# A change to a kernel

A Trainium2 kernel in Tile. Each change is traced through the code before it is run; then its result is given, and at the end why.

## The inputs

From the reference program:

~~~python
D_MODEL = 1024
BATCH = 1
SEQ = 512
DEPTH = 2
MLA_HEADS = 8
MLA_NOPE = 64
MLA_ROPE = 32
MLA_V = 64
Q_LORA = 384
KV_LORA = 256
ROPE_BASE = 10000.0
DSA_HEADS = 8
DSA_DIM = 64
IDX_HEADS = 8
IDX_DIM = 32
TOPK_MAX = 256
D_MIX = MLA_HEADS * MLA_V + DSA_HEADS * DSA_DIM
N_EXPERTS = 16
N_GROUPS = 4
EXPERTS_PER_GROUP = N_EXPERTS // N_GROUPS
TOP_K_EXPERTS = 2
GROUP_SCORE_K = 2
D_FF_EXPERT = 512
ALPHA = (2.0 * DEPTH) ** 0.25
BETA = (8.0 * DEPTH) ** -0.25
Q_BLOCK = 128
LN_EPS = 1e-5
RMS_EPS = 1e-6
SPLIT_SIZES = (Q_LORA, KV_LORA, MLA_ROPE, DSA_HEADS * DSA_DIM, DSA_DIM, DSA_DIM,
               IDX_HEADS * IDX_DIM, IDX_DIM, IDX_HEADS)
SPLIT_POINTS = tuple(int(v) for v in np.cumsum(SPLIT_SIZES)[:-1])
IN_COLS = int(sum(SPLIT_SIZES))
DSA_V_START = int(sum(SPLIT_SIZES[:5]))
kernel_name = 'hybrid_mla_dsa_grouped_moe_deepnorm'
_drawn_inputs = setup_inputs
def setup_inputs(seed: int = 0) -> dict:
    key = jax.random.key(seed)
    ks = jax.random.split(key, 20)
    f32 = jnp.float32
    nrm = lambda k, shape, s: jax.random.normal(k, shape, f32) * s
    col_scale = np.ones((IN_COLS,), np.float32)
    col_scale[DSA_V_START:DSA_V_START + DSA_DIM] = BETA
    w_in = nrm(ks[1], (DEPTH, D_MODEL, IN_COLS), D_MODEL ** -0.5) * jnp.asarray(col_scale)
    return {
        'x': jax.random.normal(ks[0], (BATCH, SEQ, D_MODEL), f32),
        'w_in': w_in,
        'q_norm_g': 1.0 + nrm(ks[2], (DEPTH, Q_LORA), 0.02),
        'w_q_up': nrm(ks[3], (DEPTH, Q_LORA, MLA_HEADS * (MLA_NOPE + MLA_ROPE)), Q_LORA ** -0.5),
        'kv_norm_g': 1.0 + nrm(ks[4], (DEPTH, KV_LORA), 0.02),
        'w_uk': nrm(ks[5], (DEPTH, KV_LORA, MLA_HEADS * MLA_NOPE), KV_LORA ** -0.5),
        'w_uv': nrm(ks[6], (DEPTH, KV_LORA, MLA_HEADS * MLA_V), BETA * KV_LORA ** -0.5),
        'w_o': nrm(ks[7], (DEPTH, D_MIX, D_MODEL), BETA * D_MIX ** -0.5),
        'ln1_g': 1.0 + nrm(ks[8], (DEPTH, D_MODEL), 0.02),
        'ln1_b': nrm(ks[9], (DEPTH, D_MODEL), 0.02),
        'router_w': nrm(ks[10], (D_MODEL, N_EXPERTS), D_MODEL ** -0.5),
        'router_bias': nrm(ks[11], (N_EXPERTS,), 0.01),
        'w_gate': nrm(ks[12], (DEPTH, N_EXPERTS, D_MODEL, D_FF_EXPERT), BETA * D_MODEL ** -0.5),
        'w_up': nrm(ks[13], (DEPTH, N_EXPERTS, D_MODEL, D_FF_EXPERT), BETA * D_MODEL ** -0.5),
        'w_down': nrm(ks[14], (DEPTH, N_EXPERTS, D_FF_EXPERT, D_MODEL), BETA * D_FF_EXPERT ** -0.5),
        'ln2_g': 1.0 + nrm(ks[15], (DEPTH, D_MODEL), 0.02),
        'ln2_b': nrm(ks[16], (DEPTH, D_MODEL), 0.02),
    }
def setup_inputs(seed=0):
    import zlib
    import numpy as np
    out = dict(_drawn_inputs(seed))
    spreads = {}
    factors = {'q_norm_g': 8.0, 'kv_norm_g': 8.0, 'router_bias': 3.895}
    for name, (base, spread) in spreads.items():
        noise = np.random.default_rng([zlib.crc32(name.encode()), seed]).standard_normal(out[name].shape)
        drawn = base * np.exp(spread * noise) if base else spread * noise
        out[name] = __import__('jax').numpy.asarray(drawn.astype(out[name].dtype))
    for name, factor in factors.items():
        out[name] = (out[name] * factor).astype(out[name].dtype)
    return out
~~~

## The kernel

This version passes the check below. Parts that the changes do not touch are left out, as marked.

~~~python
import numpy as np
from contextlib import ExitStack
import concourse.bass as bass
import concourse.tile as tile
from concourse import mybir
from concourse._compat import with_exitstack
F32 = mybir.dt.float32
BF = mybir.dt.bfloat16
F16 = mybir.dt.float16
F32R = mybir.dt.float32r
I32 = mybir.dt.int32
AF = mybir.ActivationFunctionType
OP = mybir.AluOpType
AX = mybir.AxisListType
L, T, D = 2, 512, 1024
NT = T // 128
NE, FF = 16, 512
ALPHA = (2.0 * L) ** 0.25
CAP = 128
BIG = 1e30
NU4, NX1, NU5, NBIG, NHL = 9, 4, 3, 12, 4
POOL_EVERY = 4
LOWER = 1500
NJ = 3
LATE = NE - NJ
QAT = 0
LAG = 2
AHEAD = 5
HEADS = "m0 m1d0 m2d1 m3d2 d3"
SC_MLA = 96.0 ** -0.5
SC_IDX = 32.0 ** -0.5
SC_IW = 8.0 ** -0.5
T_S, T_IQ, T_DKV, T_KVA, T_QA, T_DQ = 0, 1, 3, 4, 6, 9
N_COLT = 13
_C = {}
# ... lines 36 to 40 left out
NCONST = _off
NKEEP = _C["rkr"][0]
def make_rows():
    t = np.arange(128)[:, None] + 128 * np.arange(NT)[None, :]
    rows = np.stack([t - 1024, 2 * t - 1024], axis=1)[..., None].repeat(NE, -1).reshape(128, 2 * NT * NE)
    return np.concatenate([rows, np.broadcast_to(np.arange(128)[None, :] + 1, (128, 128))], axis=1)
def make_consts():
    c = np.zeros((128, NCONST), np.float32)
    def put(name, a):
        o, w = _C[name]
        c[:, o:o + w] = a
# ... lines 52 to 59 left out
    put("gw", np.broadcast_to(np.tile(4.0 - np.arange(4), 4)[None], (128, 16)))
# ... lines 61 to 63 left out
def make_angles():
    half = 16
    inv = (np.float32(10000.0) ** (-np.arange(half, dtype=np.float32) / np.float32(half))).astype(np.float32)
    ang = (np.arange(T, dtype=np.float32)[None, :] * inv[:, None]).astype(np.float32)
    cos = np.cos(ang).astype(np.float32)
    sin = np.sin(ang).astype(np.float32)
    cos2 = np.concatenate([cos, cos])
    sin2 = np.concatenate([-sin, sin])
    base = np.arange(128)[:, None] - (np.arange(512)[None, :] - 384)
    parts = (np.concatenate([cos2, sin2, cos2, sin2]), np.where(base >= 0, 0.0, BIG).astype(mybir.dt.np(BF)),
             base.astype(np.float16))
    return np.concatenate([np.ascontiguousarray(a).view(np.float32) for a in parts], axis=1)
@with_exitstack
def block_kernel(ctx, tc, xT0, x0, win, wqk, wuv, wo, gvec, lnp, rw, rb, wgu, wdn, consts, angles, stripd, rowsd, out):
    nc = tc.nc
    PS = bass.MemoryType.PSUM
    cst = ctx.enter_context(tc.tile_pool(name="cst", bufs=1))
    big = ctx.enter_context(tc.tile_pool(name="big", bufs=NBIG))
    hlp = ctx.enter_context(tc.tile_pool(name="hlp", bufs=NHL))
    sl = ctx.enter_context(tc.tile_pool(name="sl", bufs=1))
    sm = ctx.enter_context(tc.tile_pool(name="sm", bufs=2))
    psp = ctx.enter_context(tc.tile_pool(name="psp", bufs=1, space=PS))
    drm = ctx.enter_context(tc.tile_pool(name="drm", bufs=1, space=bass.MemoryType.DRAM))
    cn = cst.tile([128, NKEEP], F32, name="cn")
    strip = cst.tile([128, 256], BF, name="strip")
    gv = cst.tile([128, L, 21], F32, name="gv")
    rwt = cst.tile([128, 8, NE], F32, name="rwt")
    rbt = cst.tile([128, NE], F32, name="rbt")
    rvs = cst.tile([128, 2 * NT * NE + 128], F16, name="rvs")
    rv = rvs[:, :2 * NT * NE].rearrange("p (c m) -> p c m", c=2)
    slot = rvs[:, 2 * NT * NE:]
    def C(name, a=0, b=None):
        o, w = _C[name]
        return cn[:, o + a:o + (w if b is None else b)]
    ident = C("id")
    def load_consts():
        nc.sync.dma_start(gv, gvec)
        nc.sync.dma_start(cn, consts[:, :NKEEP])
        nc.sync.dma_start(strip, stripd)
        nc.sync.dma_start(rwt, rw)
        nc.sync.dma_start(rvs, rowsd)
        nc.sync.dma_start(rbt, bass.AP(tensor=rb.tensor, offset=rb.offset, ap=[[0, 128], [1, NE]]))
        nc.vector.tensor_scalar(rbt, rbt, 0.5, None, op0=OP.add)
    def u4(name, dt=F32):
        return sl.tile([128, 1024], dt, name=name, tag="u4", bufs=NU4)
    def x4(name, dt=F32):
        return sl.tile([128, 1024], dt, name=name, tag="x4", bufs=NX1)
    def u4p(name, dt=F32):
        t = u4(name, dt)
        return t[:, :512], t[:, 512:]
    def x4p(name, dt=F32):
        t = x4(name, dt)
        return t[:, :512], t[:, 512:]
    def u5(name):
        return sl.tile([128, 1280], F32, name=name, tag="u5", bufs=NU5)
    def h2(name, dt=F32):
        return sl.tile([128, 512], dt, name=name, tag="h2", bufs=2)
    def ps(tag):
        return psp.tile([128, 512], F32, name=tag, bufs={"mm": 4, "tr": 2, "pv": 2}[tag])
    def bigt(dt=F32):
        return big.tile([128, 2048], dt, name="big")
    nlo = [0]
    def split(hi, lo, src, eng=None):
        i = nc.scalar.copy(hi, src).ins
        (eng or nc.vector).tensor_sub(lo, src, hi.bitcast(F32))
        return i
    def copy_rows(out, src):
        nc.sync.dma_start(out.bitcast(F32), src.bitcast(F32))
    def granule(raw, g, eng=None, tile=None):
        if eng is None:
            nlo[0] += 1
            eng = nc.gpsimd if nlo[0] % POOL_EVERY == 0 else nc.vector
        t = hlp.tile([128, 2, 1024], F32R, name="hl") if tile is None else tile
        split(t[:, 0], t[:, 1], raw[:, g * 1024:(g + 1) * 1024], eng)
        return t[:, 0], t[:, 1]
    mhalf = cst.tile([128, 8], F32, name="mhalf")
    nc.vector.memset(mhalf, -0.5)
    def rsqrt(v, n, tag):
        y = sm.tile([128, n], F32, name=tag + "y")
        return y, nc.gpsimd.tensor_tensor(y, v, mhalf[:, :n], op=OP.pow).ins
    def transpose4(src, c0, tag="tr"):
        p = ps(tag)
        for k in range(4):
            last_T[0] = nc.tensor.transpose(p[:, k * 128:(k + 1) * 128], src[:, c0 + k * 128:c0 + (k + 1) * 128],
                                            ident).ins
        return p
    last_T = [None]
    def warm(n, tile, after):
        with tc.issue_after(after):
            for _ in range(2 * n):
                after = nc.tensor.matmul(tile[:, :256], strip[:, :128], strip, start=True, stop=True).ins
        return after
    last_load, last_mask = [None], [None]
    def ln_param(l, k, r):
        with tc.issue_after(last_load[0]):
            t, a = u4("lnp"), lnp[l, k]
            last_load[0] = nc.sync.dma_start(t, bass.AP(tensor=a.tensor, offset=a.offset, ap=[[0, 128], [1, D]])).ins
            r.append(t)
    xdr = [drm.tile([T, D], F32, name=f"xdr{l}") for l in range(L)]
    ydr = [drm.tile([2 * T, D], F32, name=f"ydr{l}") for l in range(L)]
    iqd = drm.tile([2, 2, 128, 384], F32, name="iqd")
    x1d = drm.tile([T, D], F32, name="x1d")
    def mm3(p, wh, wl, xh, xl, first, last):
        n = len(wh)
        for k in range(n):
            nc.tensor.matmul(p, wh[k], xh[k], start=(first and k == 0), stop=False)
            nc.tensor.matmul(p, wh[k], xl[k], start=False, stop=False)
        for k in range(n):
            nc.tensor.matmul(p, wl[k], xh[k], start=False, stop=(last and k == n - 1))
    def load_win(l, s, wraw):
        w = bigt()
        n = min(2, N_COLT - 2 * s) * 1024
        last_load[0] = nc.sync.dma_start(w[:, :n], win[l, :, 2 * s * 1024:2 * s * 1024 + n]).ins
        wraw[s] = w
    def attention(l, xh, xl, wraw, first, rest, x_dram):
        xh, xl = ([t.rearrange("p (k t) -> p k t", k=4) for t in x] for x in (xh, xl))
        def raw(s):
            for i in range(s + 1):
                if i not in wraw:
                    load_win(l, i, wraw)
            return wraw[s]
# ... lines 185 to 202 left out
        def weights(ct, eng=None):
            w = granule(raw(ct // 2), ct % 2, eng or (nc.gpsimd if ct >= 3 else None))
            if ct + AHEAD < N_COLT:
                raw((ct + AHEAD) // 2)
            return w
        def project(p, w, ts, jj=(0, 1, 2), end=2):
            for j in jj:
                for k in range(8):
                    x = (xl if j == 2 else xh)[k // 4][:, k % 4, ts]
                    nc.tensor.matmul(p[:, ts], w[j == 1][:, k * 128:(k + 1) * 128], x, start=(j + k == 0),
                                     stop=(j == end and k == 7))
        ke, ko = x4p("ke")
        at = u4("at")
# ... lines 216 to 225 left out
        S, SR = u4p("S")
# ... lines 227 to 253 left out
        dvt = sm.tile([128, NT, 128], F16, name="oh").rearrange("p a b -> p (a b)").bitcast(F32).rearrange("p (a b) -> p a b", a=NT)
        iwt = sm.tile([128, NT, 8], F32, name="iwt", bufs=1)
# ... lines 256 to 260 left out
        DD3 = sm.tile([128, 128], F32, name="dd3", bufs=1)
        DD = [[C("d0")], [DDt[:, 0:256]], [DDt[:, 256:640]], [DDt[:, 640:1024], DD3]]
        kvg = u4p("kvg")
        sqk = u4p("sqk")
        def latents(i):
            p = proj(T_KVA + i)
            nc.scalar.activation(kvg[i], p, AF.Copy, scale=gv[:, l, 3 + i:4 + i])
            nc.scalar.activation(sqk[i], p, AF.Square)
        KVA_AT = ((1,0), (3,0))
        for i in range(1, NT):
# ... lines 271 to 293 left out
            for _ in range(16):
                m8 = sm.tile([128, 8], F32, name="m8")
# ... lines 296 to 329 left out
        for i in range(4):
# ... lines 331 to 339 left out
            if i == 0:
                p = ps("pv")
# ... lines 342 to 346 left out
                ms = sm.tile([128, 8], F32, name="ms")
# ... lines 348 to 354 left out
                    p = ps("pv")
# ... lines 356 to 382 left out
        def wq(h, k):
            j = 3 * h + k
            if j // 8 == len(wqu):
                wqu.append(granule(wqs[(j // 8 + 1) // 2], (j // 8 + 1) % 2, nc.gpsimd))
            return [t[:, j % 8 * 128:(j % 8 + 1) * 128] for t in wqu[j // 8]]
        ch, cl = ([bigt(F32R).rearrange("p (k t) -> p k t", k=8) for _ in range(2)] for _ in range(2))
        pta, ptb = bigt(), bigt()
        PTS = [[(pta, 0), (pta, 512), (pta, 896), (pta, 1152)],
# ... lines 391 to 393 left out
        PO = [0, 128, 384, 768]
        def softmax_T(score, mask):
# ... lines 396 to 398 left out
            mn = sm.tile([128, NT], F32, name="mn")
            su = sm.tile([128, NT], F32, name="su")
            P = u5("P")
# ... lines 402 to 409 left out
            rc = sm.tile([128, NT], F32, name="rc")
# ... lines 411 to 416 left out
                p = ps("tr")
# ... lines 418 to 422 left out
        def pv(*heads):
            for kb in range(NT):
                for n, (p, (pt, _), val, s, _) in enumerate(heads):
                    i = nc.tensor.matmul(p[s * 64:(s + 1) * 64, kb * 128:], val(kb), pt[kb],
                                         start=(kb == 0), stop=(kb == NT - 1), skip_group_check=True).ins
                    if n == 0:
                        tc.add_manual_dep(i, heads[1][1][1][kb].name,
# ... lines 430 to 437 left out
        def queries(hp):
            qs[hp] = u4p("q")
            for s in range(2):
                p = ps("mm")
                mm3(p, *zip(*(wq(2 * hp + s, k) for k in range(3))), *zip(*qg), True, True)
                nc.vector.tensor_mul(qs[hp][s], p, cto if s else cte)
# ... lines 444 to 449 left out
            po = ps("pv")
# ... lines 451 to 454 left out
                def score(p, i, n):
                    nc.tensor.matmul(p[:, :n], q[:, i * 128:(i + 1) * 128], kk[:, :n], start=True, stop=True)
# ... lines 457 to 459 left out
            po = ps("pv")
            for s in order:
                h = 2 * hp + s
                def score(p, i, n):
                    q = dqs[hp // 2][:, hp % 2 * 2 + s, i * 128:(i + 1) * 128]
                    n = max(n, 256)
                    nc.tensor.matmul(p[:, :n], q, kh[:, :n], start=True, stop=False)
                    nc.tensor.matmul(p[:, :n], q, kl[:, :n], start=False, stop=True)
# ... lines 468 to 507 left out
        for j in range(2):
            nc.gpsimd.tensor_tensor(wgb[:, :, j, :], rwt,
                                    gv[:, l, 5 + 8 * j:13 + 8 * j][:, :, None].to_broadcast([128, 8, NE]), op=OP.mult)
        p = ps("pv")
        for k in range(8):
            nc.tensor.matmul(p[:, :2 * NE], C("ones"), wgb[:, k], start=(k == 0), stop=(k == 7))
        c01 = sm.tile([128, 2 * NE], F32, name="c01", bufs=1)
        nc.scalar.copy(c01, p[:, :2 * NE])
        R = route_tiles()
        lg = sm.tile([128, NT * NE], F32, name="lg", bufs=1)
        zs = [u4("z") for _ in range(NT)]
        for t in range(2):
            nc.sync.dma_start(zs[t], x_dram[t * 128:(t + 1) * 128, :])
        pre = {("gu", 0): load_gu(l, 0), "x1": []}
        gr, pp = {}, {}
        def mix(t, k, ii=(0, 1)):
            if k == 0:
                pp[t] = [ps("mm"), ps("mm")]
            if t % 2 == 0:
                gr[t // 2, k] = granule(wos[k // 2], k % 2)
            wh, wl = gr[t // 2, k]
            xa, xb = (x[t // 2][:, k, t % 2 * 128:(t % 2 + 1) * 128] for x in (ch, cl))
            for x, w, first, last in ((xa, wh, k == 0, False), (xa, wl, False, False), (xb, wh, False, k == 7)):
                for i in ii:
                    R["pe"] = nc.tensor.matmul(pp[t][i], x, w[:, i * 512:(i + 1) * 512], start=first, stop=last).ins
        xts, pls, sums = {}, {}, {}
        def residual(t, i):
            if i == 0:
                xts[t], pls[t], sums[t] = u4p("xt"), ps("pv"), sm.tile([128, 2, 6], F32, name="lns")
            zi = zs[t][:, i * 512:(i + 1) * 512]
            nc.vector.scalar_tensor_tensor(zi, zi, ALPHA, pp[t][i], op0=OP.mult, op1=OP.add)
            nc.vector.bn_stats(sums[t][:, i], zi)
        def turn(t, i):
            nc.scalar.copy(xts[t][i], transpose4(zs[t], 512 * i))
        def logits(t, i):
            for k in range(4 * i, 4 * i + 4):
                R["pe"] = nc.tensor.matmul(pls[t][:, :NE], xts[t][i][:, (k % 4) * 128:(k % 4 + 1) * 128],
                                           wgb[:, k, 0, :], start=(k == 0), stop=(k == 7)).ins
        def half(t, i):
            residual(t, i)
            turn(t, i)
            logits(t, i)
        mvs, rss = {}, {}
        def moments(t):
            mv = mvs[t] = sm.tile([128, 2], F32, name="lnm")
            nc.vector.bn_aggr(mv, sums[t].rearrange("p a b -> p (a b)"))
            v = sm.tile([128, 1], F32, name="lnv")
            i = nc.vector.tensor_scalar(v, mv[:, 1:2], 1e-5, None, op0=OP.add).ins
            rss[t], _ = rsqrt(v, 1, "ln")
            return i
        def centre(t):
            x1 = x4("x1")
            pre["x1"].append(x1)
            nc.vector.scalar_tensor_tensor(x1, zs[t], mvs[t][:, 0:1], g, op0=OP.subtract, op1=OP.mult)
        def scores(t):
            lt, m = lg[:, t * NE:(t + 1) * NE], mvs[t][:, 0:1]
            nc.vector.scalar_tensor_tensor(lt, c01[:, :NE], m, pls[t][:, :NE], op0=OP.mult, op1=OP.subtract)
            return nc.vector.scalar_tensor_tensor(lt, lt, rss[t], c01[:, NE:], op0=OP.mult, op1=OP.subtract).ins
        def scaled(t, a, b_):
            c = slice(a * 512, b_ * 512)
            x1 = pre["x1"][t]
            nc.vector.scalar_tensor_tensor(x1[:, c], x1[:, c], rss[t], b[:, c], op0=OP.mult, op1=OP.add)
            if b_ == 2:
                (nc.sync if t == NT - 1 else nc.scalar).dma_start(xdr[l][t * 128:(t + 1) * 128, :], x1)
        def norm(t):
            with tc.issue_after(moments(t)):
                centre(t)
                i = scores(t)
            with tc.issue_after(i):
                scaled(t, 0, 2)
        def places(t):
            if t == 0:
                pre["oh"] = h2("oh0")
            nc.vector.tensor_scalar(pre["oh"][:, t * 128:(t + 1) * 128], slot, R["pos"][:, t * NE:t * NE + 1], None,
                                    op0=OP.is_equal)
        def gather(t, i):
            for k in range(4):
                nc.tensor.matmul(pre["xT"][i][:, k * 128:(k + 1) * 128],
                                 pre["x1"][t][:, i * 512 + k * 128:i * 512 + (k + 1) * 128],
                                 pre["oh"][:, t * 128:(t + 1) * 128], start=(t == 0 and k == 0),
                                 stop=(t == NT - 1 and k == 3), skip_group_check=True)
        pre["g0"] = []
        def first(k, tile=None):
            pre["g0"].append(granule(pre["gu", 0][k // 2], k % 2, nc.vector, tile))
        for s in range(16):
            if s >= LAG:
                t, k = 2 * ((s - LAG) // 8) + 1, (s - LAG) % 8
                mix(t, k)
                if t == 1 and k == 7:
                    half(1, 0)
                    half(1, 1)
                    norm(1)
                    nc.sync.dma_start(zs[3], x_dram[3 * 128:, :])
                    pre["gu", 1] = load_gu(l, 1)
                    pre["xg"] = xg_tile(), xg_tile()
                    route(R, lg, 0, 2)
                    places(0)
                    places(1)
            t, k = 2 * (s // 8), s % 8
            mix(t, k)
            if k == 7 and t == 0:
                half(0, 0)
                half(0, 1)
                norm(0)
                nc.sync.dma_start(zs[2], x_dram[2 * 128:3 * 128, :])
        pre["wd", 0] = load_wd(l, 0)
        for k in range(2):
            first(k, bigt(F32R).rearrange("p (a b) -> p a b", a=2))
        half(2, 0)
        half(2, 1)
        E = mybir.EngineType
        with tc.manual_schedule(engines={E.DVE, E.Activation, E.PE}):
            moments(2)
            centre(2)
            for i in range(2):
                for k in range(8 - LAG, 8):
                    mix(3, k, (i,))
                if i == 0:
                    residual(3, 0)
                    scores(2)
                    scaled(2, 0, 1)
            pre["xT"] = ps("mm"), ps("mm")
            turn(3, 0)
            residual(3, 1)
            R["warm"] = ps("tr")
            warm(2, R["warm"], last_T[0])
            moments(3)
            turn(3, 1)
            logits(3, 0)
            centre(3)
            gather(0, 0)
            logits(3, 1)
            scores(3)
            first(2)
            scaled(2, 1, 2)
            gather(0, 1)
            gather(1, 0)
            gather(1, 1)
            route(R, lg, 2, 4, lambda: (warm(2, R["warm"], R["pe"]), scaled(3, 0, 1)))
            places(2)
            places(3)
            route_count(R)
            scaled(3, 1, 2)
            gather(2, 0)
            gather(3, 0)
            gather(2, 1)
            gather(3, 1)
        return R, pre
    def xg_tile():
        t = u5("xg")[:, :D]
        with tc.issue_after(last_mask[0].ins):
            nc.gpsimd.memset(t, 0.0)
        return t
    def load_gu(l, e, part=None, after=None):
        ws = []
        for k in range(4) if part is None else (part,):
            w = bigt()
            i = nc.sync.dma_start(w, wgu[l, e, :, 2048 * k:2048 * (k + 1)]).ins
            if after is not None:
                tc.add_manual_dep(i, after.name, mybir.DependencyInfo(mybir.DependencyClass.Sync,
                                                                      mybir.DependencyReason.DATA),
                                  reason="small transfers first")
            ws.append(w)
        return ws if part is None else ws[0]
    def load_wd(l, e):
        ws = []
        for k in range(2):
            w = bigt()
            last_load[0] = nc.sync.dma_start(w, wdn[l, e, :, 2048 * k:2048 * (k + 1)]).ins
            ws.append(w)
        return ws
    def route_tiles():
        W = NT * NE
        R = {n: sm.tile([128, W], F32, name="r_" + n, bufs=1) for n in ("pos", "gm")}
        R["a2"] = sm.tile([128, W], F16, name="r_a2", bufs=1)
        R["sel"] = sm.tile([128, W], BF, name="r_sel", bufs=1)
        R["gates"] = sm.tile([128, 2 * NT], F32, name="r_gates", bufs=1)
        R["cmi"] = sm.tile([128, 1], I32, name="r_cmi", bufs=1)
        R["rv"] = sm.tile([128, NT * NE, 2], F16, name="r_rv", bufs=1)
# ... lines 687 to 691 left out
    def route(R, lg, ta, tb, while_placing=lambda: None):
        n = tb - ta
        W = n * NE
        cs = slice(ta * NE, tb * NE)
        def st(m=W):
            t = R["scr"][:, R["o"]:R["o"] + m]
            R["o"] += m
            return t
        def tok(t):
            return t.rearrange("p (t e) -> p t e", t=n)
        def v4(t):
            return t.rearrange("p (g a b) -> p g a b", a=4, b=4)
        def v16(t):
            return t.rearrange("p (g a) -> p g a", a=16)
        G = 4 * n
        gm = R["gm"][:, cs]
        sel = R["sel"][:, cs]
        bia = st()
        nc.scalar.activation(gm, lg[:, cs], AF.Tanh, scale=-0.5)
        nc.vector.scalar_tensor_tensor(tok(bia), tok(gm), 0.5, rbt[:, None, :].to_broadcast([128, n, NE]),
                                       op0=OP.mult, op1=OP.add)
        b4 = bia.rearrange("p (g j) -> p g j", j=4)
        pr = st(G * 6).rearrange("p (g j) -> p g j", j=6)
        nc.vector.tensor_add(pr[:, :, 0:3], b4[:, :, 0:3], b4[:, :, 1:4])
        nc.vector.tensor_add(pr[:, :, 3:5], b4[:, :, 0:2], b4[:, :, 2:4])
        nc.vector.tensor_add(pr[:, :, 5:6], b4[:, :, 0:1], b4[:, :, 3:4])
        gs = st(G)
        nc.vector.reduce_max(gs, pr, axis=AX.X)
        gs4 = gs.rearrange("p (t g) -> p t g", t=n)
        mx = st(n)
        nc.vector.reduce_max(mx, gs4, axis=AX.X)
        ge = st(G)
        ge4 = ge.rearrange("p (t g) -> p t g", t=n)
        nc.vector.tensor_tensor(ge4, gs4, mx[:, :, None].to_broadcast([128, n, 4]), op=OP.is_equal)
        nc.vector.tensor_mul(ge, ge, C("gw", 0, G))
        nc.vector.reduce_max(mx, ge4, axis=AX.X)
        nc.vector.tensor_tensor(ge4, ge4, mx[:, :, None].to_broadcast([128, n, 4]), op=OP.is_equal)
        t1, t2 = st(4 * W), st(4 * W)
        lt = C("lt")[:, None, :].to_broadcast([128, G, 16])
        bj = b4[:, :, :, None].to_broadcast([128, G, 4, 4])
        bi = b4[:, :, None, :].to_broadcast([128, G, 4, 4])
        nc.vector.tensor_tensor(v4(t1), bi, bj, op=OP.is_ge)
        nc.vector.tensor_tensor(v4(t2), bi, bj, op=OP.is_gt)
        nc.vector.tensor_mul(v16(t1), v16(t1), lt)
        nc.vector.tensor_max(t1, t1, t2)
        rk = st()
        nc.vector.reduce_sum(rk, t1.rearrange("p (a b) -> p a b", b=4), axis=AX.X)
        nc.vector.scalar_tensor_tensor(sel.rearrange("p (g j) -> p g j", j=4), rk.rearrange("p (g j) -> p g j", j=4),
                                       1.5, ge[:, :, None].to_broadcast([128, G, 4]), op0=OP.is_lt, op1=OP.mult)
        pc = ps("pv")
        for t in range(ta, tb):
            o = (t - ta) * NE
            for u in range(t + 1):
                R["pe"] = nc.tensor.matmul(pc[:, o:o + NE], strip[:, 128:256] if u < t else strip[:, 0:128],
                                           R["sel"][:, u * NE:(u + 1) * NE], start=(u == 0), stop=(u == t)).ins
        while_placing()
        nc.vector.tensor_mul(R["pos"][:, cs], pc[:, :W], sel)
        R["t1"] = t1
    def route_count(R):
        cm = sm.tile([128, 2], F32, name="cs")
        nc.vector.reduce_max(cm[:, 0:1], R["pos"], axis=AX.X)
        pm = ps("tr")
        nc.tensor.transpose(pm[0:1, 0:128], cm[:, 0:1], ident)
        nc.vector.reduce_max(cm[0:1, 1:2], pm[0:1, 0:128], axis=AX.X)
        nc.vector.tensor_copy(R["cmi"][0:1], cm[0:1, 1:2])
    def second(a2, t1, sel):
        s4 = sel.rearrange("p (g j) -> p g j", j=4)
        nc.vector.tensor_tensor(t1.rearrange("p (g a b) -> p g a b", a=4, b=4),
                                s4[:, :, None, :].to_broadcast([128, 16, 4, 4]),
                                s4[:, :, :, None].to_broadcast([128, 16, 4, 4]), op=OP.mult)
        t16 = t1.rearrange("p (g a) -> p g a", a=16)
        nc.vector.tensor_mul(t16, t16, C("lt")[:, None, :].to_broadcast([128, 16, 16]))
        with nc.allow_low_precision(reason="a count up to 4"):
            nc.vector.reduce_sum(a2, t1.rearrange("p (a b) -> p a b", b=4), axis=AX.X)
    def route_rest(R):
        W = NT * NE
        sel, gm, a2 = R["sel"], R["gm"], R["a2"]
        scr = u4("route2")
        t1, ws = scr[:, :4 * W], scr[:, 4 * W:4 * W + NT]
        def tok(t):
            return t.rearrange("p (t e) -> p t e", t=NT)
        second(a2, t1, sel)
        nc.vector.tensor_add(R["rv"][:, :, 1], rv[:, 1], a2)
        nc.vector.tensor_scalar(gm, gm, 0.5, 0.5, op0=OP.mult, op1=OP.add)
        nc.vector.tensor_mul(gm, gm, sel)
        nc.vector.reduce_sum(ws, tok(gm), axis=AX.X)
        nc.vector.reciprocal(ws, ws)
        nc.vector.scalar_tensor_tensor(tok(gm), tok(gm), 1.0 / ALPHA, ws[:, :, None].to_broadcast([128, NT, NE]),
                                       op0=OP.mult, op1=OP.mult)
        t2 = scr[:, 5 * W:6 * W]
        nc.vector.tensor_mul(t1[:, :W], gm, a2)
        nc.vector.reduce_sum(R["gates"][:, NT:], tok(t1[:, :W]), axis=AX.X)
        nc.vector.tensor_sub(t2, gm, t1[:, :W])
        nc.vector.reduce_sum(R["gates"][:, :NT], tok(t2), axis=AX.X)
    def silu_mul(h, pg, pu):
        nc.scalar.activation(h, pg, AF.Silu)
        nc.vector.tensor_mul(h, h, pu)
    def ffn_plain(l, e, xg):
        def piece(w, k):
            t = u4("wp")
            nc.sync.dma_start(t, w[l, bass.ds(e, 1), :, k * 1024:(k + 1) * 1024].rearrange("o p m -> p (o m)"))
            return t
        xt = u4p("xt")
# ... lines 795 to 805 left out
        py = [ps("pv"), ps("pv")]
# ... lines 807 to 813 left out
    def experts(l, r, pre):
        scat = []
        st = {}
        def listed(e):
            oh = sm.tile([128, NT, 128], F16, name="oh")
            for t in range(NT):
                nc.vector.tensor_scalar(oh[:, t, :], slot, r["pos"][:, t * NE + e:t * NE + e + 1], None,
                                        op0=OP.is_equal)
            ii = sm.tile([128, 2], I32, name="ii", bufs=6)
            st.setdefault(e, {}).update(xg=pre["xg"][e % 2], ii=ii, oh=oh)
        def fetch(e):
            listed(e)
            index(e, 0, 1 if e < 2 else 2)
            return nc.gpsimd.indirect_dma_start(out=st[e]["xg"], out_offset=None, in_=xdr[l],
                                                in_offset=bass.IndirectOffsetOnAxis(ap=st[e]["ii"][:, 0:1], axis=0),
                                                bounds_check=T - 1, oob_is_err=False).ins
        def both(f, g):
            return lambda: (f(), g())
        def index(e, a, b):
            p = ps("mm")[:, :b - a]
            for t in range(NT):
                c = t * NE + e
                m = rv[:, 0, c:c + 1] if b == 1 else r["rv"][:, c, a:b]
                st[e]["pe"] = nc.tensor.matmul(p, st[e]["oh"][:, t, :], m, start=(t == 0), stop=(t == NT - 1)).ins
            st[e]["i"] = nc.vector.tensor_scalar(st[e]["ii"][:, a:b], p, 1024.0, None, op0=OP.add).ins
        def rows_T(e, i):
            if i == 0:
                st[e]["x"] = u4("xh", F32R), u4("xl", F32R)
            xh, xl = st[e]["x"]
            p = transpose4(st[e]["xg"], 512 * i) if e else pre["xT"][i]
            st[e]["c"] = split(xh[:, i * 512:(i + 1) * 512], xl[:, i * 512:(i + 1) * 512], p)
        def gate_up(e, between):
            xh, xl = st[e]["x"]
            pg, pu = ps("mm"), ps("mm")
# ... lines 848 to 862 left out
        def h_T(e):
            p = transpose4(st[e]["h"], 0)
            hh, hl = u4p("hT", F32R)
            r["anchor"] = split(hh, hl, p)
            st[e]["hT"] = (hh, hl)
        def down(e, between=None):
            hh, hl = st[e]["hT"]
            py = [ps("mm" if e == NE - 1 else "pv") for _ in range(2)]
# ... lines 871 to 879 left out
            if e >= LATE:
                y = bigt(F32R).rearrange("p (a b) -> p a b", a=2)
                gs = st[e]["gs"]
                def parts():
                    for i in range(2):
                        yh, yl = (y[:, j, i * 512:(i + 1) * 512] for j in range(2))
                        nc.scalar.activation(yh, py[i], AF.Copy, scale=gs)
                        nc.vector.scalar_tensor_tensor(yl, py[i], gs, yh.bitcast(F32), op0=OP.mult, op1=OP.subtract)
                r["y"].append(y)
                return parts() if e < NE - 1 else parts
            y = u4("y")
            for i in range(2):
                nc.scalar.copy(y[:, i * 512:(i + 1) * 512], py[i])
            scatter(e, y)
        def scatter(e, y):
            s = nc.gpsimd.indirect_dma_start(out=ydr[l], in_=y, in_offset=None,
                                             out_offset=bass.IndirectOffsetOnAxis(ap=st[e]["ii"][:, 1:2], axis=0),
                                             bounds_check=2 * T - 1, oob_is_err=False)
            for o in scat:
                tc.declare_no_dep(s.ins, o.ins, reason="rows of other tokens")
            scat.append(s)
        def late_rows(e):
            if (e - LATE) % 2 == 0:
                r["ohT"] += u4p("ohT", F32R)
            ohT, of = r["ohT"][e - LATE], h2("of")
            nc.gpsimd.tensor_copy(of, st[e]["oh"].rearrange("p a b -> p (a b)"))
            nc.scalar.copy(ohT, transpose4(of, 0))
            p = ps("pv")
            for t in range(NT):
                nc.tensor.matmul(p[:, 0:1], of[:, t * 128:(t + 1) * 128], r["gm"][:, t * NE + e:t * NE + e + 1],
                                 start=(t == 0), stop=(t == NT - 1))
            gs = sm.tile([128, 1], F32, name="gs")
            nc.vector.tensor_copy(gs, p[:, 0:1])
            st[e]["gs"] = gs
        fetch(1)
        with tc.manual_schedule(engines={mybir.EngineType.SP}):
            overflow(l, r)
            pre["gu", 2] = load_gu(l, 2)
        st[0] = {}
        rows_T(0, 0)
        rows_T(0, 1)
        for e in range(NE):
            between = {}
            if e:
                between[2] = lambda: h_T(e - 1)
            if e + 1 < NE:
                between[5] = lambda: rows_T(e + 1, 0)
                between[6] = lambda: rows_T(e + 1, 1)
            if LATE - 1 <= e < NE - 1:
                between[3] = lambda: late_rows(e + 1)
            if e == 0:
                between[4] = lambda: (route_rest(r), index(1, 1, 2))
                between[6] = both(between[6], lambda: (listed(0), index(0, 1, 2)))
                between[7] = lambda: fetch(2)
            if e == 1:
                between[4] = lambda: fetch(3)
            if e and e + 3 < NE:
                between[7] = lambda: fetch(e + 3)
            gate_up(e, between)
            if e:
                down(e - 1, (lambda: h_T(e)) if e == NE - 1 else None)
            if e + 1 < NE and ("wd", e + 1) not in pre:
                pre["wd", e + 1] = load_wd(l, e + 1)
            if e + 3 < NE:
                pre["gu", e + 3] = load_gu(l, e + 3)
        y_parts = down(NE - 1)
        r["ys"], pre["win"], ln = [], {}, []
        for t in range(NT):
            r["ys"].append(load_y(l, t))
            if t == (1 if l + 1 < L else 2):
                ln_param(l, 2, ln)
# ... lines 951 to 954 left out
    def overflow(l, r):
        cnt = nc.values_load(r["cmi"][0:1, 0:1], min_val=0, max_val=T,
                             skip_runtime_bounds_check_because="a count of at most T tokens")
        od = drm.tile([NE, 128, NT], F32, name=f"od{l}")
        with tc.If(cnt > CAP):
            W = NT * NE
            scr = u4("oscr")
            ov, de = scr[:, :W], scr[:, W:2 * W]
            om = scr[:, 2 * W:3 * W].rearrange("p (e m) -> p e m", e=NE)
            nc.vector.tensor_scalar(ov, r["pos"], float(CAP) + 0.5, None, op0=OP.is_gt)
            d3 = de.rearrange("p (t e) -> p t e", t=NT)
            a2 = scr[:, 3 * W:4 * W]
            second(a2, scr[:, 4 * W:8 * W], r["sel"])
            nc.vector.tensor_add(d3, a2.rearrange("p (t e) -> p t e", t=NT),
                                 C("tok2")[:, :, None].to_broadcast([128, NT, NE]))
            nc.vector.tensor_scalar(de, de, -4096.0, None, op0=OP.add)
            nc.vector.tensor_mul(de, de, ov)
            nc.vector.tensor_scalar(de, de, 4096.0, None, op0=OP.add)
            nc.vector.tensor_copy(om, de.rearrange("p (t e) -> p e t", t=NT))
            nc.sync.dma_start(od.rearrange("e p m -> p e m"), om)
            with tc.For_i(0, NE, 1) as e:
                oe = sm.tile([128, 1], F32, name="o_oe", bufs=1)
                with tc.For_i(0, NT, 1) as t:
                    nc.sync.dma_start(oe, od[bass.ds(e, 1), :, bass.ds(t, 1)].rearrange("o p m -> p (o m)"))
                    oi = sm.tile([128, 1], I32, name="o_oi", bufs=1)
                    nc.vector.tensor_copy(oi, oe)
                    xr = u4("xr")
                    nc.sync.dma_start(xr, xdr[l].rearrange("(t p) d -> t p d", p=128)[bass.ds(t, 1)].rearrange(
                        "o p d -> p (o d)"))
                    ffn_plain(l, e, xr)
                    nc.gpsimd.indirect_dma_start(out=ydr[l],
                                                 out_offset=bass.IndirectOffsetOnAxis(ap=oi, axis=0),
                                                 in_=xr, in_offset=None, bounds_check=2 * T - 1, oob_is_err=False)
    def load_y(l, t):
        y = bigt()
        with tc.issue_after(last_load[0]):
            last_load[0] = nc.sync.dma_start(y, ydr[l][2 * t * 128:2 * (t + 1) * 128, :].rearrange("(p a) d -> p (a d)", a=2)).ins
        return y
    def add_y(r, xs, t, a, two=False):
        y, ga = r["ys"][t][:, a * D:(a + 1) * D], r["gates"][:, a * NT + t:a * NT + t + 1]
        if two:
            nc.scalar.activation(y, y, AF.Copy, scale=ga)
            nc.gpsimd.tensor_add(xs[t], xs[t], y)
        else:
            nc.vector.scalar_tensor_tensor(xs[t], y, ga, xs[t], op0=OP.mult, op1=OP.add)
    def combine(l, r, y_parts, g, b, xs, win):
        last = l == L - 1
        xh, xl = ((None if last else [bigt(F32R), bigt(F32R)]) for _ in range(2))
        ys, pz, nm, va, rs, xt, ws = r["ys"], {}, {}, {}, {}, {}, {}
        def join(t, *ee):
            for e, i in ((e, i) for e in ee for i in range(2)):
                if e == 0:
                    pz[t, i] = ps("tr" if last and t == 2 else "pv" if t in (1, 2) else "mm")
                for j in range(2):
                    nc.tensor.matmul(pz[t, i], r["ohT"][e][:, t * 128:(t + 1) * 128],
                                     r["y"][e][:, j, i * 512:(i + 1) * 512], start=(e + j == 0),
                                     stop=(e == NJ - 1 and j == 1 and not (last and t == 3)))
        def mean(t):
            ss = sm.tile([128, 2], F32, name="cs")
            for i in range(2):
                zi = xs[t][:, i * 512:(i + 1) * 512]
                nc.vector.scalar_tensor_tensor(zi, pz[t, i], 1.0, zi, op0=OP.mult, op1=OP.add, accum_out=ss[:, i:i + 1])
            nm[t] = sm.tile([128, 1], F32, name="cnm")
            nc.vector.tensor_scalar(nm[t], ss[:, 0:1], ss[:, 1:2], -1.0 / D, op0=OP.add, op1=OP.mult)
            va[t] = sm.tile([128, 1], F32, name="cq")
            nc.scalar.activation(ys[t][:, :D], xs[t], AF.Square, bias=nm[t], accum_out=va[t])
        def var(t):
            v = sm.tile([128, 1], F32, name="cv")
            nc.vector.tensor_scalar(v, va[t], 1.0 / D, 1e-5 / ALPHA ** 2, op0=OP.mult, op1=OP.add)
            rs[t], _ = rsqrt(v, 1, "cl")
        def scale(t):
            nc.vector.scalar_tensor_tensor(xs[t], xs[t], nm[t], g, op0=OP.add, op1=OP.mult)
        def finish(t, i):
            c = slice(i * 512, (i + 1) * 512)
            z = xs[t][:, c]
            nc.vector.scalar_tensor_tensor(z, z, rs[t], b[:, c], op0=OP.mult, op1=OP.add)
            if last:
                store(t, c)
        def store(t, c=slice(0, D)):
            (nc.sync if last else nc.scalar).dma_start((out if last else x1d)[t * 128:(t + 1) * 128, c], xs[t][:, c])
        def parts(t, i):
            xt[t, i] = transpose4(xs[t], 512 * i, ("tr", "mm", "pv", "mm")[t]).rearrange("p (a b) -> p a b", a=4)
            nc.scalar.copy(cols(xh, t, i), xt[t, i])
        def cols(x, t, i):
            return x[i].rearrange("p (k t) -> p k t", k=4)[:, :, t * 128:(t + 1) * 128]
        def small(t, i):
            nc.vector.tensor_sub(cols(xl, t, i), xt[t, i], cols(xh, t, i).bitcast(F32))
        def copy_w(c):
            t = hlp.tile([128, 2, 1024], F32R, name="hl")
            src = win[c // 2][:, c % 2 * 1024:(c % 2 + 1) * 1024]
            nc.scalar.copy(t[:, 0], src)
            ws[c] = t[:, 0], t[:, 1], src
        def sub_w(c, eng=nc.vector):
            hi, lo, src = ws[c]
            eng.tensor_sub(lo, src, hi.bitcast(F32))
        def split_w(c, eng):
            copy_w(c)
            sub_w(c, eng)
        def gates_of(t):
            d = u4("dg")
            for a in range(2):
                ga = r["gates"][:, a * NT + t:a * NT + t + 1]
                nc.gpsimd.tensor_tensor(d[:, a * 128:(a + 1) * 128], ident, ga.to_broadcast([128, 128]), op=OP.mult)
            return d
        def join_y(t, d):
            for a in range(2):
                for i in range(2):
                    nc.tensor.matmul(pz[t, i], d[:, a * 128:(a + 1) * 128],
                                     ys[t][:, a * D + i * 512:a * D + (i + 1) * 512], start=False, stop=(a == 1))
        def normal(t):
            nr = sm.tile([128, 2], F32, name="cs")[:, 0:1]
            nc.vector.tensor_mul(nr, nm[t], rs[t])
            nc.scalar.activation(xs[t], xs[t], AF.Identity, bias=nr, scale=rs[t])
        def gain(t):
            nc.vector.tensor_mul(xs[t], xs[t], g)
            nc.gpsimd.tensor_add(xs[t], xs[t], b)
            store(t)
        E = mybir.EngineType
# ... lines 1073 to 1159 left out
        def rest():
            for u in range(2, 4):
                for i in range(2):
                    parts(u, i)
                for i in range(2):
                    small(u, i)
                store(u)
# ... lines 1167 to 1169 left out
    warmed = nc.tensor.matmul(ps("tr")[:, :256], strip[:, :128], strip, start=True, stop=True).ins
    warm(11, ps("tr"), warmed)
# ... lines 1172 to 1185 left out
        r, pre = attention(l, xh, xl, wraw, ws, rest, src)
# ... lines 1187 to 1213 left out
    gu = np.concatenate([a["w_gate"].reshape(L, NE, 8, 128, FF), a["w_up"].reshape(L, NE, 8, 128, FF)], axis=4)
# ... lines 1215 to 1232 left out
def kernel(**inputs):
# ... lines 1234 to 1237 left out
    args = [nc.dram_tensor(n, v.shape, mybir.dt.from_np(v.dtype), kind="ExternalInput").ap()
            for n, v in arrays.items()]
    args.append(nc.dram_tensor("out_0_dram", (1, T, D), F32, kind="ExternalOutput").ap()
# ... lines 1241 to 1246 left out
~~~

## The check

Each version is built for the chip and then run in the instruction-level simulator with its race detector on. The run must end, and the outputs must be finite and agree with the reference within bounds. A version can fail by a data race, a semaphore race, a deadlock, NaN or inf, wrong values, a read of memory that it has not written, or a refusal by the build. The simulator fills memory that was never written with NaN and refuses most reads of bytes that still belong to an earlier tile. Tile gives a tile its slot at its first write; tiles of one tag take their slots in the order in which the code first writes them, while other ready work may be reordered; a deadlock over slots is found when the kernel is built.

## Change 1, to the kernel above

~~~diff
--- before.py
+++ after.py
@@ -531,15 +531,21 @@
                 for i in ii:
                     R["pe"] = nc.tensor.matmul(pp[t][i], x, w[:, i * 512:(i + 1) * 512], start=first, stop=last).ins
         xts, pls, sums = {}, {}, {}
-        def residual(t, i):
+        def residual(t, i, stats=True):
             if i == 0:
-                xts[t], pls[t], sums[t] = u4p("xt"), ps("pv"), sm.tile([128, 2, 6], F32, name="lns")
+                sums[t] = sm.tile([128, 2, 6], F32, name="lns")
             zi = zs[t][:, i * 512:(i + 1) * 512]
-            nc.vector.scalar_tensor_tensor(zi, zi, ALPHA, pp[t][i], op0=OP.mult, op1=OP.add)
-            nc.vector.bn_stats(sums[t][:, i], zi)
+            nc.vector.scalar_tensor_tensor(zi, zi, ALPHA, pp[t][i], op0=OP.mult, op1=OP.add,
+                                           accum_out=None if stats else sums[t][:, i, 0:1])
+            if stats:
+                nc.vector.bn_stats(sums[t][:, i], zi)
         def turn(t, i):
+            if i == 0:
+                xts[t] = u4p("xt")
             nc.scalar.copy(xts[t][i], transpose4(zs[t], 512 * i))
         def logits(t, i):
+            if i == 0:
+                pls[t] = ps("pv")
             for k in range(4 * i, 4 * i + 4):
                 R["pe"] = nc.tensor.matmul(pls[t][:, :NE], xts[t][i][:, (k % 4) * 128:(k % 4 + 1) * 128],
                                            wgb[:, k, 0, :], start=(k == 0), stop=(k == 7)).ins
@@ -549,16 +555,25 @@
             logits(t, i)
         mvs, rss = {}, {}
         def moments(t):
-            mv = mvs[t] = sm.tile([128, 2], F32, name="lnm")
-            nc.vector.bn_aggr(mv, sums[t].rearrange("p a b -> p (a b)"))
+            mvs[t] = sm.tile([128, 2], F32, name="lnm")
+            nc.vector.bn_aggr(mvs[t], sums[t].rearrange("p a b -> p (a b)"))
+            return inverse(t, 1.0)
+        def squares(t):
+            m = mvs[t] = sm.tile([128, 2], F32, name="lnm")
+            nc.vector.tensor_scalar(m[:, 0:1], sums[t][:, 0, 0:1], sums[t][:, 1, 0:1], 1.0 / D, op0=OP.add, op1=OP.mult)
+            pre["x1"].append(x4("x1"))
+            nc.scalar.activation(pre["x1"][t], zs[t], AF.Square, bias=m[:, 0:1], scale=-1.0, accum_out=m[:, 1:2])
+        def inverse(t, c):
             v = sm.tile([128, 1], F32, name="lnv")
-            i = nc.vector.tensor_scalar(v, mv[:, 1:2], 1e-5, None, op0=OP.add).ins
+            i = nc.vector.tensor_scalar(v, mvs[t][:, 1:2], c, 1e-5, op0=OP.mult, op1=OP.add).ins
             rss[t], _ = rsqrt(v, 1, "ln")
             return i
-        def centre(t):
-            x1 = x4("x1")
-            pre["x1"].append(x1)
-            nc.vector.scalar_tensor_tensor(x1, zs[t], mvs[t][:, 0:1], g, op0=OP.subtract, op1=OP.mult)
+        def centre(t, a=0, b_=2):
+            if t == len(pre["x1"]):
+                pre["x1"].append(x4("x1"))
+            c = slice(a * 512, b_ * 512)
+            nc.vector.scalar_tensor_tensor(pre["x1"][t][:, c], zs[t][:, c], mvs[t][:, 0:1], g[:, c], op0=OP.subtract,
+                                           op1=OP.mult)
         def scores(t):
             lt, m = lg[:, t * NE:(t + 1) * NE], mvs[t][:, 0:1]
             nc.vector.scalar_tensor_tensor(lt, c01[:, :NE], m, pls[t][:, :NE], op0=OP.mult, op1=OP.subtract)
@@ -587,8 +602,13 @@
                                  pre["oh"][:, t * 128:(t + 1) * 128], start=(t == 0 and k == 0),
                                  stop=(t == NT - 1 and k == 3), skip_group_check=True)
         pre["g0"] = []
-        def first(k, tile=None):
-            pre["g0"].append(granule(pre["gu", 0][k // 2], k % 2, nc.vector, tile))
+        def first_hi(k):
+            t = bigt(F32R).rearrange("p (a b) -> p a b", a=2) if k < 2 else hlp.tile([128, 2, 1024], F32R, name="hl")
+            nc.scalar.copy(t[:, 0], pre["gu", 0][k // 2][:, k % 2 * 1024:(k % 2 + 1) * 1024])
+            pre["g0"].append((t[:, 0], t[:, 1]))
+        def first_lo(k):
+            hi, lo = pre["g0"][k]
+            nc.vector.tensor_sub(lo, pre["gu", 0][k // 2][:, k % 2 * 1024:(k % 2 + 1) * 1024], hi.bitcast(F32))
         for s in range(16):
             if s >= LAG:
                 t, k = 2 * ((s - LAG) // 8) + 1, (s - LAG) % 8
@@ -611,47 +631,59 @@
                 norm(0)
                 nc.sync.dma_start(zs[2], x_dram[2 * 128:3 * 128, :])
         pre["wd", 0] = load_wd(l, 0)
-        for k in range(2):
-            first(k, bigt(F32R).rearrange("p (a b) -> p a b", a=2))
-        half(2, 0)
-        half(2, 1)
         E = mybir.EngineType
         with tc.manual_schedule(engines={E.DVE, E.Activation, E.PE}):
-            moments(2)
-            centre(2)
-            for i in range(2):
-                for k in range(8 - LAG, 8):
-                    mix(3, k, (i,))
-                if i == 0:
-                    residual(3, 0)
-                    scores(2)
-                    scaled(2, 0, 1)
+            for k in range(2):
+                first_hi(k)
+                first_lo(k)
+            residual(2, 0, False)
+            residual(2, 1, False)
+            squares(2)
+            for k in range(8 - LAG, 8):
+                mix(3, k, (0,))
+            turn(2, 0)
+            turn(2, 1)
             pre["xT"] = ps("mm"), ps("mm")
+            residual(3, 0)
+            inverse(2, 1.0 / D)
+            centre(2, 0, 1)
+            for k in range(8 - LAG, 8):
+                mix(3, k, (1,))
+            residual(3, 1)
+            moments(3)
+            centre(2, 1, 2)
+            logits(2, 0)
+            logits(2, 1)
             turn(3, 0)
-            residual(3, 1)
             R["warm"] = ps("tr")
-            warm(2, R["warm"], last_T[0])
-            moments(3)
             turn(3, 1)
             logits(3, 0)
-            centre(3)
             gather(0, 0)
             logits(3, 1)
+            scores(2)
+            centre(3, 0, 1)
             scores(3)
-            first(2)
-            scaled(2, 1, 2)
+            first_hi(2)
+            centre(3, 1, 2)
             gather(0, 1)
             gather(1, 0)
             gather(1, 1)
-            route(R, lg, 2, 4, lambda: (warm(2, R["warm"], R["pe"]), scaled(3, 0, 1)))
+            warm(6, R["warm"], R["pe"])
+            route(R, lg, 2, 4, lambda: scaled(2, 0, 1))
+            first_hi(3)
             places(2)
             places(3)
-            route_count(R)
+            cm = route_count(R)
+            scaled(2, 1, 2)
+            scaled(3, 0, 1)
             scaled(3, 1, 2)
             gather(2, 0)
+            gather(2, 1)
+            cm()
             gather(3, 0)
-            gather(2, 1)
             gather(3, 1)
+            first_lo(2)
+            first_lo(3)
         return R, pre
     def xg_tile():
         t = u5("xg")[:, :D]
@@ -750,10 +782,12 @@
     def route_count(R):
         cm = sm.tile([128, 2], F32, name="cs")
         nc.vector.reduce_max(cm[:, 0:1], R["pos"], axis=AX.X)
-        pm = ps("tr")
-        nc.tensor.transpose(pm[0:1, 0:128], cm[:, 0:1], ident)
-        nc.vector.reduce_max(cm[0:1, 1:2], pm[0:1, 0:128], axis=AX.X)
-        nc.vector.tensor_copy(R["cmi"][0:1], cm[0:1, 1:2])
+        def over_tokens():
+            pm = ps("tr")
+            nc.tensor.transpose(pm[0:1, 0:128], cm[:, 0:1], ident)
+            nc.vector.reduce_max(cm[0:1, 1:2], pm[0:1, 0:128], axis=AX.X)
+            nc.vector.tensor_copy(R["cmi"][0:1], cm[0:1, 1:2])
+        return over_tokens
     def second(a2, t1, sel):
         s4 = sel.rearrange("p (g j) -> p g j", j=4)
         nc.vector.tensor_tensor(t1.rearrange("p (g a b) -> p g a b", a=4, b=4),
@@ -923,14 +957,14 @@
             if e:
                 between[2] = lambda: h_T(e - 1)
             if e + 1 < NE:
-                between[5] = lambda: rows_T(e + 1, 0)
-                between[6] = lambda: rows_T(e + 1, 1)
+                between[5 if e else 6] = lambda: rows_T(e + 1, 0)
+                between[6 if e else 7] = lambda: rows_T(e + 1, 1)
             if LATE - 1 <= e < NE - 1:
                 between[3] = lambda: late_rows(e + 1)
             if e == 0:
                 between[4] = lambda: (route_rest(r), index(1, 1, 2))
-                between[6] = both(between[6], lambda: (listed(0), index(0, 1, 2)))
-                between[7] = lambda: fetch(2)
+                between[6] = both(lambda: (listed(0), index(0, 1, 2)), between[6])
+                between[7] = both(lambda: fetch(2), between[7])
             if e == 1:
                 between[4] = lambda: fetch(3)
             if e and e + 3 < NE:
~~~

### Trace

1. The diff, hunk by hunk.
- `residual`, `turn`, `logits`: the `xt` pair (tag `u4`) and `pls` (tag `pv`) are created later. `residual` gains `accum_out` into `sums[t][:, i, 0:1]`.
- `moments` splits into `moments`, `squares`, `inverse`; `centre` works by halves. Tags `lnm`, `lnv`, `lny`, `x4`.
- `first` becomes `first_hi` (ACT) and `first_lo` (DVE). Tiles `big` for k < 2, `hl` for k = 2, 3.
- The manual section now holds the first two splits and all of token tile 2 from its residuals on. Order on DVE, ACT and PE changes; `warm` moves; `pre["g0"]` gets four entries.
- `route_count` returns its second half as a closure (tag `tr`, `cs`, `cmi`).
- `experts` moves `rows_T(1, *)` to slots 6 and 7 of e = 0, behind `index` and `fetch(2)`.

2. Does the new mean and variance have the right value? `residual(2, i, False)` writes the sum of z over 512 columns into `sums[2][:, i, 0:1]`, the same form as `mean` with `op1=OP.add` and `accum_out`. `squares` forms `(s0 + s1) * 1/D`, then Square of `-z + m`, summed into `m[:, 1:2]`. `inverse(2, 1.0 / D)` gives sum/D + 1e-5, and `moments(3)` passes 1.0 after `bn_aggr`. Both are the variance plus epsilon. Only columns that were written are read.

3. Does `pre["x1"]` index correctly? After tiles 0 and 1 its length is 2. `squares(2)` appends index 2, so `centre(2, 0, 1)` finds length 3 and does not append. `centre(3, 0, 1)` appends index 3 and `centre(3, 1, 2)` does not. That is four `x4` tiles for `NX1 = 4`. The Square result in `x1[2]` is overwritten by both halves of `centre(2)` before `gather(2, *)` reads it. Tile orders ACT's write before DVE's. Closed.

4. PSUM tags. `mm` has four banks: `pp[2]` two, `pp[3]` two. `pre["xT"]` is first written at `gather(0, 0)` and `gather(0, 1)`, after both residuals of tile 2 on DVE. `pv` has two: `pls[2]`, `pls[3]`, then `pc` in `route`, whose slot comes after `scores(2)`. `tr` has two: turns (2,0), (2,1), (3,0), (3,1), then `R["warm"]`, first written by `warm(6, ...)`, then `pm`. Each of the four turns has its ACT copy in front on ACT's list. These tags do not by themselves block.

5. `hl` has `NHL = 4` slots. At the end of the loop `gr[1, 4]` to `gr[1, 7]` hold them. `mix(3, 4)` and `mix(3, 5)` run at s = 14 and 15, since s - LAG = 12 and 13. So k = 4 and 5 are released, and `first_hi(2)` and `first_hi(3)` can take those two. `gr[1, 6]` and `gr[1, 7]` stay until `mix(3, 6, (1,))` and `mix(3, 7, (1,))`. Closed.

6. `big` has `NBIG = 12` slots. The moved splits take two. Which twelve are held when `first_hi(0)` wants its tile?
- `ch` and `cl` are two `bigt` tiles each, 8 x 256 columns. `mix` reads `x[t // 2]`, so index 0 serves t = 0, 1 and index 1 serves t = 2, 3.
- `wos[k // 2]` for k = 0..7 is four tiles; `pre["gu", 0]` is four. Together 4 + 4 + 4 = 12 during the loop's start.
- At s = 9, `load_gu(l, 1)` asks for four. They come from `ch[0]`, `cl[0]` (last read by `mix(1, 7)`) and from `wos[0]`, `wos[1]` (last read by the granules of `mix(2, 3)`).
- After the loop `load_wd(l, 0)` asks for two, from `wos[2]`, `wos[3]`, last read in the granules of `mix(2, 7)`.
- Held now: gu0 four, gu1 four, wd0 two, `ch[1]`, `cl[1]`. That is 12 of 12.
gu0, gu1 and wd0 are written before the two new tiles in code order, so they have their slots first. gu0[0] is released only after `first_lo(1)` at the earliest, and gu1 and wd0 wait for experts 1 and 0. So the thirteenth, for `first_hi(0)`, needs `ch[1]` or `cl[1]`, and `first_hi(1)` needs the other.

7. When are `ch[1]` and `cl[1]` released? Their last readers are `mix(3, 6, (1,))` and `mix(3, 7, (1,))` on PE: `xa` reads `ch[1]`, `xb` reads `cl[1]`. Both halves of `ii` read them, so the pass with `(0,)` does not free them.

8. What stands in front of that second pass on PE? The manual list reads: `mix(3, 6..7, (0,))`, the transposes of `turn(2, 0)` and `turn(2, 1)`, then `mix(3, 6..7, (1,))`. `turn(2, 0)` reads `zs[2][:, :512]`, written by `residual(2, 0, False)` on DVE.

9. What stands in front of that residual on DVE? The same manual section lists `first_lo(0)` and `first_lo(1)` before it. `first_lo(0)` reads `hi`, written by `nc.scalar.copy(t[:, 0], ...)` of `first_hi(0)`, and writes that same `big` tile. The chain is:
- `first_hi(0)` waits for a `big` slot, so for `mix(3, 7, (1,))` or its neighbour;
- that matmul stands behind `turn(2, 0)` on PE;
- `turn(2, 0)` waits for `residual(2, 0)`;
- `residual(2, 0)` stands behind `first_lo(0)` on DVE;
- `first_lo(0)` waits for `first_hi(0)`.
The chain is closed.

10. Did the order before have the same cycle? There the two `first` calls and `half(2, *)` stood ahead of `manual_schedule`. The scheduler could place `half(2, *)` ahead of the blocked splits, and both passes of `mix(3, *)` needed only `residual(3, 0)`, not a split. Moving them inside the section removes that freedom: its engines are named as DVE, Activation and PE, exactly those in the cycle.

11. Remaining places. `over_tokens` reads `cm[:, 0:1]` after `reduce_max`, and `cmi` is written before `overflow` loads it. In `experts`, `rows_T(1, 1)` at slot 7 follows `fetch(2)`, which gathers into `pre["xg"][0]`, while `rows_T(1, *)` reads `pre["xg"][1]`. How `gate_up` consumes four entries of `pre["g0"]` is in left-out lines and is not guessed at.

12. Weighing. The values, indices and PSUM tags traced hold. The `big` count is full at 12, and the release of the next slot lies behind work that itself waits for that slot, on fixed engine orders. This does not depend on timing. The forecast is a slot deadlock found when the kernel is built. The remaining doubt is how strictly the manual section binds the first two splits.

Verdict before the run: it deadlocks (chance of passing: 7 in 100).

### Result

The version deadlocked.

~~~text
DeadlockException: Deadlock detected!
Tile r_rv_7710 (needed by I-7711, InstTensorCopy from kernel.py::719) is waiting for a slot of tag 'r_rv' (without tag= or offset=, a tile's tag is its name) of pool 'sm' (bufs=1); all of that tag's slots are held by r_rv_2044.
Tile big_2421 (needed by I-2422, InstTensorCopy from kernel.py::607) is waiting for a slot of tag 'big' (without tag= or offset=, a tile's tag is its name) of pool 'big' (bufs=12); all of that tag's slots are held by big_2054, big_2056, big_2058, big_2060, big_2277, big_2279, big_2281, big_2283, big_2415, big_2417, big_990, big_992.
Tile oh_2863 (needed by I-2864, InstTensorScalarPtr from kernel.py::854) is waiting for a slot of tag 'oh' (without tag= or offset=, a tile's tag is its name) of pool 'sm' (bufs=2); all of that tag's slots are held by oh_2608, oh_2833.
If the tiles on a line above must be live at the same time, raise bufs= for their tag or give some of them another tag.
  line 1276, in kernel: with tile.TileContext(nc) as tc:
~~~

## Trying a fix

Steps 6 to 9 found it: `big_2421`, wanted by I-2422 at line 607, is the tile of `first_hi(0)`, and the twelve holders of `big` are step 6's. The two early splits must follow the second `mix(3, k, (1,))` pass on every listed engine.

~~~diff
--- before.py
+++ after.py
@@ -634,7 +634,4 @@
         E = mybir.EngineType
         with tc.manual_schedule(engines={E.DVE, E.Activation, E.PE}):
-            for k in range(2):
-                first_hi(k)
-                first_lo(k)
             residual(2, 0, False)
             residual(2, 1, False)
@@ -653,4 +650,7 @@
             moments(3)
             centre(2, 1, 2)
+            for k in range(2):
+                first_hi(k)
+                first_lo(k)
             logits(2, 0)
             logits(2, 1)
~~~

Nothing ahead of the second `mix(3, k, (1,))` pass now waits for a split, so `ch[1]` and `cl[1]` can be released and their two slots serve the splits. The order of `big` tiles and of `pre["g0"]` is unchanged. The `oh` and `r_rv` lines look like consequences. What remains is a second fault behind this one, above all how the left-out lines of `gate_up` take four entries; that weighs less than the closed chain. Chance of passing: 80 in 100.

The patched version passed the check.

The run confirms that the two splits no longer close the chain and that no second fault that the check finds hid behind it; the patched version was not run on a chip. The patch cures the fault and keeps the rest of the change, giving up the splits' early place in the section. "must follow the second" pass "on every listed engine" is too strong: putting `first_lo` behind `residual(2, 1, False)` on DVE would likely also break the chain, untested.

## Why change 1 failed

Slots of one tag go in the code order of first writes, as the section on the check states, and a manual section fixes each listed engine's order. A slot's release must therefore not stand, along those lists and the data dependences between them, behind work that waits for that slot. In the passing kernel the two `first` calls and `half(2, *)` stood outside the section, and its PE list began with the `mix(3, *)` passes.

On a chip. The build stops while the instructions are being ordered, so no program exists and nothing reaches a chip.

The trace in hindsight. The forecast was right, and steps 6 to 9 decided it. Step 10 is false in "both passes of `mix(3, *)` needed only `residual(3, 0)`": they needed no residual of tile 2 or 3. `residual(3, 0)` is on DVE, the two passes are adjacent on PE, and both `pp[3]` tiles already existed from the loop. Its conclusion stands. The doubt in step 12, how strictly the manual section binds the splits, is settled by the result. Step 11 left the fourth `pre["g0"]` entry to left-out lines; the patched version keeps four entries and passes.

To carry over. When a change moves tile-allocating work into a section with fixed engine order, count the held slots of its tag at that point, and check whether the next release stands, along those fixed lists and the data dependences between them, behind the work that waits for the slot.
